# A change to a kernel

A Trainium2 kernel in raw Bass. Each change is traced through the code before it is run; then its result is given, and at the end why.

## The inputs

From the reference program:

~~~python
D_MODEL = 2048
BATCH = 1
SEQ = 512
DEPTH = 1
HEAD_DIM = 128
DN_HEADS = 6
DIL_HEADS = 4
NSA_HEADS = 6
DN_WIDTH = DN_HEADS * HEAD_DIM
DIL_WIDTH = DIL_HEADS * HEAD_DIM
NSA_WIDTH = NSA_HEADS * HEAD_DIM
MIX_WIDTH = DN_WIDTH + DIL_WIDTH + NSA_WIDTH
DN_CONV = 4
DN_CHUNK = 64
DT_MIN = 1e-3
DT_MAX = 1e-1
DIL_PATTERNS = ((128, 1), (512, 4), (2048, 16))
NSA_KV_GROUPS = 2
NSA_Q_PER_KV = NSA_HEADS // NSA_KV_GROUPS
CMP_LEN = 32
CMP_STRIDE = 16
CMP_HIDDEN = 256
SLC_BLOCK = 64
SLC_TOPK = 16
SLC_LOCAL = 2
SLC_Q_BLOCK = 32
WIN = 512
NSA_KV_COLS = 3 * 2 * NSA_KV_GROUPS * HEAD_DIM
NSA_GATE_COLS = 3 * NSA_HEADS
IN_COLS = 3 * DN_WIDTH + DN_WIDTH + 2 * DN_HEADS + 3 * DIL_WIDTH + NSA_WIDTH + NSA_KV_COLS + NSA_GATE_COLS
REL_BUCKETS = 32
REL_MAX_DIST = 2048
N_BIAS_HEADS = DIL_HEADS + NSA_HEADS
D_FF = 5632
FFN_CONV = 3
Q_BLOCK = 128
EPS = 1e-6
NEG = -1e30
kernel_name = 'hybrid_deltanet_dilated_nsa_convffn'
_drawn_inputs = setup_inputs
def setup_inputs(seed: int = 0) -> dict:
    key = jax.random.key(seed)
    ks = jax.random.split(key, 17)
    f32 = jnp.float32
    L = DEPTH
    def nrm(k, shape, scale):
        return jax.random.normal(k, shape, f32) * scale
    dt = jnp.exp(jax.random.uniform(ks[5], (L, DN_HEADS), f32, minval=math.log(DT_MIN), maxval=math.log(DT_MAX)))
    return {
        'x': nrm(ks[0], (BATCH, SEQ, D_MODEL), 1.0),
        'norm1_g': 1.0 + nrm(ks[1], (L, D_MODEL), 0.02),
        'w_in': nrm(ks[2], (L, D_MODEL, IN_COLS), D_MODEL ** -0.5),
        'dn_conv': nrm(ks[3], (L, DN_CONV, 3 * DN_WIDTH), DN_CONV ** -0.5),
        'dn_a_log': jnp.log(jax.random.uniform(ks[4], (L, DN_HEADS), f32, minval=1.0, maxval=16.0)),
        'dn_dt_bias': dt + jnp.log(-jnp.expm1(-dt)),
        'dn_norm_g': 1.0 + nrm(ks[6], (L, HEAD_DIM), 0.02),
        'cmp_pos': nrm(ks[7], (L, 2, CMP_LEN, HEAD_DIM), 0.02),
        'cmp_w1': nrm(ks[8], (L, 2, CMP_LEN * HEAD_DIM, CMP_HIDDEN), (CMP_LEN * HEAD_DIM) ** -0.5),
        'cmp_w2': nrm(ks[9], (L, 2, CMP_HIDDEN, HEAD_DIM), CMP_HIDDEN ** -0.5),
        'w_out': nrm(ks[10], (L, MIX_WIDTH, D_MODEL), MIX_WIDTH ** -0.5),
        'norm2_g': 1.0 + nrm(ks[11], (L, D_MODEL), 0.02),
        'ffn_up': nrm(ks[12], (L, D_MODEL, 2 * D_FF), D_MODEL ** -0.5),
        'ffn_conv': nrm(ks[13], (L, FFN_CONV, 2 * D_FF), FFN_CONV ** -0.5),
        'ffn_down': nrm(ks[14], (L, D_FF, D_MODEL), D_FF ** -0.5),
        'rel_bias': nrm(ks[15], (N_BIAS_HEADS, REL_BUCKETS), 0.2),
        'final_g': 1.0 + nrm(ks[16], (D_MODEL,), 0.02),
    }
def setup_inputs(seed=0):
    import zlib
    import numpy as np
    out = dict(_drawn_inputs(seed))
    spreads = {}
    factors = {'norm1_g': 4.112,
     'dn_norm_g': 7.334,
     'cmp_pos': 64.0,
     'norm2_g': 12.345,
     'final_g': 8.441,
     'rel_bias': 4.345}
    for name, (base, spread) in spreads.items():
        noise = np.random.default_rng([zlib.crc32(name.encode()), seed]).standard_normal(out[name].shape)
        drawn = base * np.exp(spread * noise) if base else spread * noise
        out[name] = jnp.asarray(drawn.astype(out[name].dtype))
    for name, factor in factors.items():
        out[name] = (out[name] * factor).astype(out[name].dtype)
    return out
~~~

## The kernel

This version passes the check below. Parts that the changes do not touch are left out, as marked.

~~~python
import math
from contextlib import ExitStack, contextmanager
from itertools import islice
import numpy as np
import concourse.bass as bass
from concourse import mybir
F32 = mybir.dt.float32
F32R = mybir.dt.float32r
ALU = mybir.AluOpType
ACT = mybir.ActivationFunctionType
AX = mybir.AxisListType
P = 128
SEQ = 512
D_MODEL = 2048
HD = 128
TB = SEQ // P
KT = D_MODEL // P
# ... lines 18 to 22 left out
FT = D_FF // P
GT = 4
N_GROUP = FT // GT
CMP_LEN, CMP_STRIDE, CMP_HID = 32, 16, 256
N_CMP = (SEQ - CMP_LEN) // CMP_STRIDE + 1
# ... lines 28 to 32 left out
QW = 512
# ... lines 34 to 36 left out
YLEN = 1024
# ... lines 38 to 43 left out
N_CST = K_LV + len(LEVELS)
# ... lines 45 to 50 left out
    def at(self, k=0, div=1, scale=1):
        v = scale * ((self.n + k) // div)
        return v if self.reg is None else self.reg * (scale * self.per // div) + v
    def enter(self, reg, per):
        self.reg, self.per, self.first = reg, per, self.n
# ... lines 56 to 68 left out
def program(nc, t):
    with ExitStack() as ctx:
        def sem(name):
            return ctx.enter_context(nc.semaphore(name))
        def sb(c, name, shape, dt=F32):
            return c.enter_context(nc.sbuf_tensor(name, shape, dt))
        h_at = -(-nc.sbuf_base // 128) * 128
# ... lines 76 to 81 left out
        cst = sb(ctx, "cst", [P, N_CST, P])
        eps_t = sb(ctx, "eps_t", [P, 1])
        one_t = sb(ctx, "one_t", [P, 1])
        bank = [ctx.enter_context(nc.psum_tensor(f"bank{i}", [P, QW], F32)) for i in range(8)]
        PB, W = bank[:4], bank[4:]
        ident, ones = cst[:, K_ID, :], cst[:, K_ONE, :]
        ob = [sb(ctx, f"head_out{g}", [P, SEQ]) for g in range(NSA_G)]
        mix_d = nc.dram_tensor("mix_scratch", (KT, P, SEQ), F32).ap()
        row_d = nc.dram_tensor("bias_row", (DIL_H + NSA_H, YLEN), F32)
        rows_d = nc.dram_tensor("bias_rows", (DIL_H + NSA_H, P, YLEN), F32)
# ... lines 92 to 99 left out
        def load_unit(sp):
# ... lines 101 to 104 left out
            src = t["weights"][u, :, :] if sp_u.reg is None else t["weights"][bass.ds(u, 1), :, :]
            if sp_u.reg is not None:
                src = src.rearrange("u p n -> p (u n)")
# ... lines 108 to 139 left out
        dve_chain, act_chain = sem("dve_chain"), sem("act_chain")
# ... lines 141 to 146 left out
        def link(dve, ins):
            step(ins)
            settle(dve)
# ... lines 150 to 157 left out
        def project(pe, pb, kt, tiles=None):
# ... lines 159 to 169 left out
        def filler(pe, units, before=None, first=0, done=0):
# ... lines 171 to 184 left out
        def spread_bias(sp, heads):
            sp.wait_ge(stored, STORED2)
            for h in heads:
                src = bass.AP(tensor=row_d, offset=h * YLEN, ap=[[0, P], [1, YLEN]])
                sp.dma_start(rows_d.ap()[h, :, :], src).then_inc(rows_in, 16)
        def load_table(sp, tab, heads, width):
            sp.wait_ge(rows_in, 16 * (DIL_H + NSA_H))
            for i, h in enumerate(heads):
                src = bass.AP(tensor=rows_d, offset=h * P * YLEN + P - 1, ap=[[YLEN - 1, P], [1, width]])
# ... lines 194 to 297 left out
        with ExitStack() as c2, nc.Block() as block:
# ... lines 299 to 305 left out
            ssq, rms = sb(c2, "dn_ssq", [P, TB]), sb(c2, "dn_rms", [P, TB])
# ... lines 307 to 346 left out
            def cumulate_pe(pe):
                pe.wait_ge(g_ok, 1)
                flat = gr[:].rearrange("p h b -> p (h b)")
# ... lines 350 to 367 left out
            def small_act(act):
# ... lines 369 to 372 left out
                astep(nc.scalar.activation(eb[:], sk[:, :, 0:DN_H].rearrange("p b h -> p h b"), ACT.Exp,
                                           scale=-1.0))
                astep(nc.scalar.activation(gate[:], sk[:, :, 2 * DN_H:].rearrange("p b c -> p c b"), ACT.Exp,
                                           scale=-1.0))
# ... lines 377 to 450 left out
                    m = nc.tensor.transpose(W[0][:, b * P:(b + 1) * P], B["A"][:, b * P:(b + 1) * P], ident)
# ... lines 452 to 459 left out
                        m = nc.tensor.transpose(W[3][:, c], B["T"][:, c], ident)
# ... lines 461 to 466 left out
                        m = nc.tensor.matmul(W[0][:, c], LT[:, lv, c], B["T"][:, c], start=True, stop=True)
# ... lines 468 to 534 left out
            def conv_steps(dve, h):
                link(dve, nc.vector.tensor_copy(cw[:], of_head(cwa, h)))
                for i, n in enumerate(("qp", "kp", "vp")):
# ... lines 538 to 545 left out
                    for k in (1, 2, 3):
                        settle(dve)
                        ins = nc.vector.scalar_tensor_tensor(
# ... lines 549 to 593 left out
            def scale_q(dve, h, part):
                if part < 2:
                    half = slice(part * SEQ // 2, (part + 1) * SEQ // 2)
# ... lines 597 to 631 left out
                link(dve, nc.vector.tensor_tensor(B["A"][:], W[2][:], B["D"][:], ALU.mult))
                nc.vector.tensor_tensor(v3(B["A"][:]), v3(B["A"][:]), bc(hp[:, C_BETA, :], P), ALU.mult)\
                    .then_inc(a_v, 1)
                dve.wait_ge(a_v, h + 1)
                link(dve, nc.vector.tensor_tensor(v3(B["T"][:]), v3(B["A"][:]), c3b(K_M1), ALU.mult))
                nc.vector.tensor_tensor(v3(B["T"][:]), c3b(K_ID), v3(B["T"][:]), ALU.subtract).then_inc(t_v, 1)
# ... lines 638 to 654 left out
                        nc.vector.tensor_tensor(B["T"][:], B["T"][:], W[2][:], ALU.subtract).then_inc(t_v, 1)
# ... lines 656 to 774 left out
        def attend_pe(pe, n, k, q, v, lg, PT, out, start, stop, fill, fills, after=None):
# ... lines 776 to 938 left out
        with ExitStack() as c4, nc.Block() as block:
# ... lines 940 to 949 left out
            pos = sb(c4, "cmp_pos", [P, 2, CMP_LEN])
# ... lines 951 to 987 left out
            def nsa_pe(pe, r, last):
# ... lines 989 to 996 left out
                def group(i):
                    return i // 2, i % 2
# ... lines 999 to 1089 left out
            def take_q(dve, r):
                for g in range(NSA_G):
# ... lines 1092 to 1094 left out
                    src = gate[:, c0:c0 + 3, :] if isinstance(c0, int) else gate[:, bass.ds(c0, 3), :]
                    step(nc.vector.tensor_copy(gs[:, 3 * g:3 * g + 3, :], src))
                settle(dve)
            def nsa_dve(dve, r, last):
# ... lines 1099 to 1110 left out
                for g in range(NSA_G):
                    dve.wait_ge(c_s, 2 * r + g + 1)
                    for b in range(TB):
                        a = TW_DIL - P - P * b + CMP_LEN - 1
                        ins = nc.vector.tensor_tensor(lc[:, g, b, :], W[g][:, b * N_CMP:(b + 1) * N_CMP],
# ... lines 1116 to 1241 left out
            def _(act):
# ... lines 1243 to 1254 left out
                for i in range(2):
                    split_hi(act, W1Q)
                    act.wait_ge(q_used, Q_CMP + W1Q * (i + 1))
                    nc.scalar.activation(hm[i][:], PB[2 + i][0:NC2, 0:CMP_HID], ACT.Gelu_apprx_tanh).then_inc(cm_a, 1)
# ... lines 1259 to 1263 left out
            def _(dve):
# ... lines 1265 to 1269 left out
                def blocks(i):
                    for g in range(NSA_G):
                        for a in range(2):
                            src = lg[:, 2 * i + g, CMP_STRIDE * a:CMP_STRIDE * (a + N_CMP)]\
                                .rearrange("p (c l) -> p c l", l=CMP_STRIDE)
                            dst = cb[:, CMP_STRIDE * a:CMP_STRIDE * (a + 1), g * N_CMP:(g + 1) * N_CMP]\
                                .rearrange("p l c -> p c l")
                            pp = pos[:, i, None, CMP_STRIDE * a:CMP_STRIDE * (a + 1)].to_broadcast([P, N_CMP, CMP_STRIDE])
                            ins = nc.vector.tensor_tensor(dst, src, pp, ALU.add)
# ... lines 1279 to 1282 left out
                def blocks_lo(i):
                    dve.wait_ge(cb_a, i + 1)
                    nc.vector.tensor_tensor(cb_lo[i], cb, cb_hi[i].bitcast(F32), ALU.subtract).then_inc(cb_l, 1)
                    dve.wait_ge(cb_l, i + 1)
                for u in range(UNITS):
                    if u in K_UNITS:
                        dve.wait_ge(q_used, Q4 - 12 + 4 * (u + 1))
                        nc.vector.tensor_tensor(KV_DST[u], PB[u % 4][:], r_row[:], ALU.mult).then_inc(kx_ev, 1)
# ... lines 1291 to 1321 left out
        CG = D_MODEL // QW
        HALF = SEQ // 2
        FAR, FARQ = 4, 4 * FFN_UNIT
        STEPQ, N_STEP = 18, CG * (N_GROUP - 1)
        c5 = ctx.enter_context(ExitStack())
        x1 = sb(c5, "x1_t", [P, KT, SEQ])
        f_hi, f_lo = sb(c5, "w_hi_far", [P, FAR, QW], F32R), sb(c5, "w_lo_far", [P, FAR, QW], F32R)
        blk = sb(c5, "w_raw_far", [P, 5, 2 * QW])
        raw_far.append(blk[:, 0:4, :].rearrange("p (s x) n -> p s (x n)", s=2))
        BX11, BX12, BX21, BX22, BD = (blk[:, i, :] for i in range(5))
        g_at = nc.sbuf_base
        g = sb(c5, "ffn_g", [P, 7, 2, SEQ], F32R)
# ... lines 1334 to 1352 stand in the diff
        Q5 = Q_HEAD + 8 * (NSA_R - 1)
        def far_hi(act, src):
            if act_q.n >= FARQ + FAR:
                act.wait_ge(q_used, act_q.at(1 - FAR))
            nc.scalar.activation(f_hi[:, act_q.n % FAR, :], src, ACT.Copy).then_inc(hi_done, 1)
            act_q.n += 1
        def far_lo(dve, src):
            dve.wait_ge(hi_done, dve_q.at(1))
            s = dve_q.n % FAR
            nc.vector.tensor_tensor(f_lo[:, s, :], src, f_hi[:, s, :].bitcast(F32), ALU.subtract).then_inc(lo_done, 1)
            dve_q.n += 1
        def unit_hi(act, n=1):
            for _ in range(n):
                act.wait_ge(raw_in[(act_q.n // 4) % 2], act_q.at(8, div=8, scale=16))
                far_hi(act, raw_quarter(act_q))
        def unit_lo(dve, n=1):
# ... lines 1369 to 1378 stand in the diff
            nc.scalar.activation(sq[:], x1[:, d, :], ACT.Square).then_inc(sq_a, 1)
        def add_square(dve, d):
            dve.wait_ge(sq_a, d + 1)
            dve.wait_ge(ss_v, d + 1)
            nc.vector.tensor_tensor(ssq[:], ssq[:], sq[:], ALU.add).then_inc(ss_v, 1)
        def residual(dve, d):
            dve.wait_ge(q_used, Q5 + (4 * (d + 1) if d > 1 else 10 + d))
            nc.vector.tensor_tensor(x1[:, d, :], x1[:, d, :], PB[d % 4][:], ALU.add).then_inc(wo_free, 1)
            dve.wait_ge(wo_free, 4 + d + 1)
        with nc.Block() as block:
            @block.sync
            def _(sp):
                for c in range(CG):
# ... lines 1392 to 1398 stand in the diff
            def _(pe):
                for u, kt in WO_FRONT[len(WO_EARLY):]:
# ... lines 1401 to 1407 left out
            def _(act):
# ... lines 1409 to 1418 left out
                act.wait_ge(g2_in, 48)
# ... lines 1420 to 1423 left out
            def _(dve):
# ... lines 1425 to 1428 left out
                nc.vector.memset(ssq[:], 0.0).then_inc(ss_v, 1)
# ... lines 1430 to 1439 left out
                dve.wait_ge(g2_in, 48)
                for d in range(H2A):
                    h2_low(dve, d)
        Q7 = Q5 + 16 * CG
        assert Q7 == FARQ
        QS = Q7 + 8 * GT
        QF = QS + STEPQ * N_STEP
        class Step:
            def __init__(self, k):
                self.k = k
            def at(self, mult, off):
                return mult * self.k + off
            def group(self):
                return self.k // CG + 1
        def g_tile(group, j):
            return g[:, 6 if j == 3 else 3 * (group % 2) + j, :, :]
# ... lines 1456 to 1461 left out
        LAST = (piece(BX11, 0), piece(BX11, 1), piece(BX12, 0), piece(BX12, 1),
                piece(BX21, 0), piece(BX21, 1), piece(BX22, 0), piece(BX22, 1),
                piece(BD, 0), piece(BD, 1), piece(BX11, 0), piece(BX11, 1),
# ... lines 1465 to 1477 stand in the diff
            SQ_SUMMED, SQ_SLOTS = KT - 4, 8
            OUT_PIECES = (*((d, d + 2) for d in range(0, KT - 2, 2)), (KT - 2, KT - 1), (KT - 1, KT))
            def fin_square(d):
                k = d % SQ_SLOTS
                return w_raw[:, k // 4, k % 4 * SEQ:(k % 4 + 1) * SEQ]
            rms_ps, rms_root, rms_ok, fin_v, out_s = (sem(f"rms_{n}") for n in "sum_ps root2 ok2 scaled out".split())
            def first_up_pe(pe):
                for u in range(2 * GT):
                    if u < 4:
                        pe.wait_ge(wo_free, 4 + KT - 4 + u + 1)
                    else:
                        pe.wait_ge(sc_v, u - 3)
                    for kt in range(KT):
                        s = pe_q.n % FAR
                        if u == 0:
                            pe.wait_ge(h2_v, kt + 1)
                        if kt % 4 == 0:
# ... lines 1495 to 1518 stand in the diff
                s = pe_q.n % FAR
                pe.wait_ge(lo_done, pe_q.at(1))
                if st.k % CG == 0:
                    pe.wait_ge(gl_v, st.at(1, kt + 1))
                x = g_tile(group, kt)
                for b in range(4):
                    if kt == 0:
                        pe.wait_ge(dn_free, st.at(4, b + 1))
                    for n, (w, part) in enumerate(((f_hi, 0), (f_lo, 0), (f_hi, 1))):
                        m = nc.tensor.matmul(W[b][:], w[:, s, b * P:(b + 1) * P], x[:, part, :],
                                             start=(kt == 0 and n == 0), stop=(kt == GT - 1 and n == 2))
                    if ends and kt == GT - 1 and b < 3:
                        m.then_inc(dn_ps, 1)
# ... lines 1532 to 1560 stand in the diff
                one = 16 * (2 if late else 1)
                two = 32 if late else 0
# ... lines 1563 to 1568 left out
                elif n == 5:
                    act.wait_ge(s_v, st.at(4, 2))
                elif n == 9:
                    act.wait_ge(in_db, st.at(32, IN0 + two + 16))
                elif n == 10:
                    act.wait_ge(s_v, st.at(4, 3))
                elif n == 12:
                    act.wait_ge(in_da, st.at(32, IN0 + two + 32))
                elif n == 13:
                    act.wait_ge(s_v, st.at(4, 4))
# ... lines 1579 to 1585 left out
            def last_hi(act, n):
                if n in LAST_READY:
                    signal, times = LAST_READY[n]
# ... lines 1589 to 1598 stand in the diff
                    return st.at(STEPQ, QS + n)
# ... lines 1600 to 1637 stand in the diff
                nc.vector.tensor_tensor(us[v], us[v], r2[:], ALU.mult).then_inc(sc_v, 1)
            def conv_up(dve, v, done, group, j):
# ... lines 1640 to 1649 stand in the diff
                dve.wait_ge(conv_v7, n + n)
                nc.vector.tensor_tensor(cg, cg, cv, ALU.mult).then_inc(prod_v, 1)
            def gate_lo(dve, n, group, j):
                dve.wait_ge(gh_a, n)
                dve.wait_ge(prod_v, n)
                x = g_tile(group, j)
                nc.vector.tensor_tensor(x[:, 1, :], cg, x[:, 0, :].bitcast(F32), ALU.subtract).then_inc(gl_v, 1)
            def down_add(dve, st, b):
                d = 4 * (st.k % CG) + b
                dve.wait_ge(q_used, st.at(STEPQ, QS + 16))
                dve.wait_ge(dn_free, st.at(4, 4 + b))
                nc.vector.tensor_tensor(x1[:, d, :], x1[:, d, :], W[b][:], ALU.add).then_inc(dn_free, 1)
            def first_sum(dve, st):
                dve.wait_ge(in_x21, st.at(16, IN0 + 16))
                dve.wait_ge(in_x22, st.at(16, IN0 + 16))
                nc.vector.tensor_tensor(BX21, BX21, BX22, ALU.add).then_inc(s_v, 1)
            def second_sum(dve, st):
                dve.wait_ge(s_v, st.at(4, 1))
                dve.wait_ge(in_x11, st.at(16, IN0 + 16))
                dve.wait_ge(lo_done, st.at(STEPQ, QS + 2))
                nc.vector.tensor_tensor(BX11, BX21, BX11, ALU.subtract).then_inc(s_v, 1)
            def fourth_sum(dve, st):
                dve.wait_ge(s_v, st.at(4, 2))
                dve.wait_ge(lo_done, st.at(STEPQ, QS + 4))
                nc.vector.tensor_tensor(BX12, BX12, BX11, ALU.subtract).then_inc(s_v, 1)
# ... lines 1675 to 1680 stand in the diff
                up, j = st.k // CG + 1, st.k % CG
                pup, pj = (up, j - 1) if j else (up - 1, GT - 1)
                prev = Step(st.k - 1)
                def add(b):
                    if before:
                        down_add(dve, prev, b)
                add(1)
                step_lo(dve, 4)
# ... lines 1689 to 1694 stand in the diff
                step_lo(dve, 6)
                step_lo(dve, 7)
# ... lines 1697 to 1702 left out
                dve.wait_ge(silu7, st.at(1, 4))
                dve.wait_ge(conv_v7, st.at(2, 8))
                nc.vector.tensor_tensor(cg, cg, cv, ALU.mult).then_inc(prod_v, 1)
# ... lines 1706 to 1712 stand in the diff
                step_lo(dve, 13)
                if not before:
                    t_low(dve, T3, 1, t3f[:, 1])
                gate_lo(dve, st.at(1, 4), pup, pj)
                step_lo(dve, 14)
# ... lines 1718 to 1734 stand in the diff
                if nxt is not None:
                    first_sum(dve, nxt)
                    step_lo(dve, 21)
                    second_sum(dve, nxt)
                else:
                    down_add(dve, st, 1)
# ... lines 1741 to 1768 stand in the diff
            @block.sync
            def _(sp):
                load_units(sp, FFN_UNIT + 2 * GT)
                src = t["ffn"]
                def load(dst, row, a, n, signal):
                    s = src[row, :, a * QW:(a + n) * QW] if isinstance(row, int) else \
                        src[bass.ds(row, 1), :, a * QW:(a + n) * QW].rearrange("u p n -> p (u n)")
                    sp.dma_start(dst, s).then_inc(signal, 16)
# ... lines 1777 to 1779 left out
                load(BX11, 0, 0, 2, in_x11)
                load(BX12, 0, 2, 2, in_x12)
# ... lines 1782 to 1794 stand in the diff
                    load(BX12, s + 1, 2, 2, in_x12)
                    split(13)
# ... lines 1797 to 1804 left out
                load(BX11, N_STEP, 10, 2, in_x11)
                sp.wait_ge(lo_done, QF + 4)
                load(BX12, N_STEP + 1, 0, 2, in_x12)
                sp.wait_ge(lo_done, QF + 6)
                load(BX21, N_STEP + 1, 2, 2, in_x21)
                for a, e in OUT_PIECES:
                    sp.wait_ge(fin_v, e)
                    sp.dma_start(t["out"][:, a:e, :], x1[:, a:e, :]).then_inc(out_s, 16)
                sp.wait_ge(out_s, 16 * len(OUT_PIECES))
            @block.tensor
            def _(pe):
                first_up_pe(pe)
                pe.wait_ge(t_lo, 6)
                for k in range(N_STEP):
                    step_pe(pe, Step(k))
                for c in range(CG):
# ... lines 1821 to 1833 stand in the diff
                    .then_inc(h2_a, 1)
            def between_act(act, j, half, n):
                if (j, half) == (0, 1):
                    t1_first(act, 2 * n)
                    t1_first(act, 2 * n + 1)
# ... lines 1839 to 1848 stand in the diff
                if (j, half) == (0, 1):
                    t1_raw(dve, 2 * n)
                    t1_raw(dve, 2 * n + 1)
                elif (j, half) == (1, 0):
                    t2_raw(dve, 2 * n)
                    t2_raw(dve, 2 * n + 1)
                elif (j, half) == (1, 1):
                    t4_raw(dve, 2 * n)
# ... lines 1857 to 1866 stand in the diff
            @block.scalar
            def _(act):
# ... lines 1869 to 1872 left out
                for j in range(GT):
                    for n in range(4):
                        unit_hi(act, 1)
                        between_act(act, j, 0, n)
# ... lines 1877 to 1883 stand in the diff
                    tap(act, 0, 0, j)
                    for n in range(4):
                        if j < GT - 1:
# ... lines 1887 to 1890 left out
                    act.wait_ge(conv_v7, 2 * j + 1)
                    nc.scalar.activation(cg, cg, ACT.Silu).then_inc(silu7, 1)
                    if j < GT - 1:
                        act.wait_ge(sc_v, 2 * j + 2)
                        tap(act, 1, 0, j)
                        act.wait_ge(prod_v, j + 1)
                        nc.scalar.activation(g_tile(0, j)[:, 0, :], cg, ACT.Copy).then_inc(gh_a, 1)
                act.wait_ge(q_used, QS)
                act.wait_ge(cp_a, 5)
                copy_out(act, uv, PB[3][:])
                act.wait_ge(h2_v, KT + 32)
                for a in range(2):
                    t_high(act, T3, a, t3f[:, a])
                for k in range(N_STEP):
                    step_act(act, Step(k))
                st = Step(N_STEP)
                act.wait_ge(sc_v, st.at(2, 8))
                tap(act, 1, N_GROUP - 1, GT - 1)
                last_hi(act, 4)
                act.wait_ge(prod_v, st.at(1, 4))
                nc.scalar.activation(g_tile(N_GROUP - 1, GT - 1)[:, 0, :], cg, ACT.Copy).then_inc(gh_a, 1)
                for n in range(5, 8):
                    last_hi(act, n)
                for d in range(KT):
# ... lines 1915 to 1917 left out
                    act.wait_ge(dn_free, 4 + 4 * N_STEP + d + 1)
                    if d >= SQ_SLOTS:
                        act.wait_ge(ss_v, KT + 1 + d - SQ_SLOTS + 1)
                    nc.scalar.activation(fin_square(d), x1[:, d, :], ACT.Square).then_inc(sq_a, 1)
                act.wait_ge(rms_ps, 2)
                nc.scalar.activation(r2[:], PB[0][:], ACT.Sqrt, bias=eps_t[:], scale=1.0 / D_MODEL).then_inc(rms_root, 1)
            def square_sum(dve, d):
                dve.wait_ge(sq_a, KT + d + 1)
                if d:
                    dve.wait_ge(ss_v, KT + 1 + d)
                    nc.vector.tensor_tensor(ssq[:], ssq[:], fin_square(d), ALU.add).then_inc(ss_v, 1)
                else:
                    nc.vector.tensor_copy(ssq[:], fin_square(d)).then_inc(ss_v, 1)
            @block.vector
            def _(dve):
                dve.sem_inc(dn_free, 4)
                residual(dve, KT - 1)
# ... lines 1935 to 1941 stand in the diff
                        between_dve(dve, j, 0, n)
                    if j == 0:
# ... lines 1944 to 1947 left out
                    nc.vector.tensor_tensor(ug, PB[2 * (j % 2)][:], r2[:], ALU.mult).then_inc(sc_v, 1)
                    conv_up(dve, 0, 2 * j + 1, 0, j)
                    if j < GT - 1:
# ... lines 1951 to 1954 left out
                        nc.vector.tensor_tensor(uv, PB[2 * (j % 2) + 1][:], r2[:], ALU.mult).then_inc(sc_v, 1)
# ... lines 1956 to 1958 left out
                    else:
                        dve.sem_inc(cp_a, 5)
                        dve.sem_inc(c_v, 1)
# ... lines 1962 to 1966 left out
                dve.wait_ge(cp_a, 6)
                dve.sem_inc(c_v, 2)
                for k in range(N_STEP):
                    step_dve(dve, Step(k), Step(k + 1) if k < N_STEP - 1 else None, k > 0)
# ... lines 1971 to 1976 stand in the diff
                far_lo(dve, LAST[4])
                gate_lo(dve, st.at(1, 4), N_GROUP - 1, GT - 1)
                for n in range(5, 8):
                    far_lo(dve, LAST[n])
                for c in range(CG):
                    if 0 < c < CG - 1:
                        for n in range(4):
                            far_lo(dve, LAST[4 * c + 4 + n])
                    for b in range(4):
                        if b < 3:
                            dve.wait_ge(dn_ps, 3 * c + b + 1)
                        else:
                            dve.wait_ge(q_used, QF + 4 * (c + 1))
                        dve.wait_ge(dn_free, 4 + 4 * N_STEP + 4 * c + b)
                        dst = x1[:, 4 * c + b, :]
                        nc.vector.tensor_tensor(dst, dst, W[b][:], ALU.add).then_inc(dn_free, 1)
                        if 0 < 4 * c + b < SQ_SUMMED:
                            square_sum(dve, 4 * c + b - 1)
                    if c == CG - 2:
# ... lines 1996 to 1999 left out
                for d in range(KT):
                    nc.vector.scalar_tensor_tensor(x1[:, d, :], x1[:, d, :], fg[:, d:d + 1], r2[:], ALU.mult, ALU.mult)\
# ... lines 2002 to 2009 left out
def constant_tiles():
# ... lines 2011 to 2020 left out
    for n, b in enumerate(LEVELS):
        out[:, K_LV + n] = level(b).T
# ... lines 2023 to 2032 left out
def stream(w_in, cmp_w1, w_out, ffn_up, ffn_down):
# ... lines 2034 to 2043 left out
        for part in range(4):
            columns(w_in, part * dn_w + h * HD)
    for h in range(DIL_H):
        for part in range(3):
# ... lines 2048 to 2082 left out
    last = np.concatenate(units[len(ups):], axis=1)
# ... lines 2084 to 2111 left out
        "cst": constant_tiles(),
# ... lines 2113 to 2122 left out
~~~

## The check

Each version is built for the chip and then run in the instruction-level simulator with its race detector on. The run must end, and the outputs must be finite and agree with the reference within bounds. A version can fail by a data race, a semaphore race, a deadlock, NaN or inf, wrong values, a read of memory that it has not written, or a refusal by the build. The simulator fills memory that was never written with NaN and refuses most reads of bytes that still belong to an earlier tile.

## Change 1, to the kernel above

~~~diff
--- before.py
+++ after.py
@@ -1334,19 +1334,19 @@
         t3_at = g_at + 3 * 2 * SEQ * 4
         t3f = nc.alloc_sbuf_tensor_at("t3_raw", [P, 2, 4, HALF], F32, offset=t3_at)
         g2, fg = sb(c5, "n2_g", [P, KT]), sb(c5, "fin_g", [P, KT])
-        fw = sb(c5, "ffn_w", [P, N_GROUP, 6 * GT])
-        y = nc.alloc_sbuf_tensor_at("y_parts", [P, 7, 2, 4, SEQ], F32R, offset=h_at)
-        t1f, t2f, t4f = (nc.alloc_sbuf_tensor_at(f"t{n}_raw", [P, 2, 4, SEQ], F32, offset=h_at + 8 * 4 * HALF * pos)
+        fwg = sb(c5, "ffn_wg", [P, 2, 6 * GT])
+        p5, ones_f = sb(c5, "ffn_p5", [P, HALF]), sb(c5, "ffn_ones", [P, P])
+        y = nc.alloc_sbuf_tensor_at("y_parts", [P, 14, 4, 2, HALF], F32R, offset=h_at)
+        t1f, t2f, t4f = (nc.alloc_sbuf_tensor_at(f"t{n}_raw", [P, 2, 4, 2, HALF], F32, offset=h_at + 8 * 4 * HALF * pos)
                          for n, pos in ((1, 6), (2, 10), (4, 12)))
         Y11, Y12, Y21, Y22, T1, T2, T3, T4 = (8, 0), (9, 1), (2, 4), (3, 5), (6, 7), (10, 11), (9, 1), (12, 13)
         PAIR_AT = (8, 0, 2, 4)
         H2A = GT
         def h2(d, part):
             a = PAIR_AT[d // 4]
-            return y[:, a // 2, part, d % 4, :]
-        def y_part(pos, part, kt=None):
-            h = slice(pos % 2 * HALF, pos % 2 * HALF + HALF)
-            return y[:, pos // 2, part, :, h] if kt is None else y[:, pos // 2, part, kt, h]
+            return y[:, a:a + 2, d % 4, part, :]
+        def pair3(ap):
+            return ap.rearrange("p (a n) -> p a n", a=2)
         ssq, sq = ob
         xr_in, g2_in, wo_free, h2_a, h2_v, sq_a, ss_v = (
             sem(n) for n in ("xr_in", "n2_g_in", "wo_free", "h2_a", "h2_v", "x1_sq", "x1_ss"))
@@ -1369,10 +1369,10 @@
             for _ in range(n):
                 far_lo(dve, raw_quarter(dve_q))
         def h2_high(act, d):
-            nc.scalar.activation(h2(d, 0), x1[:, d, :], ACT.Copy, scale=g2[:, d:d + 1]).then_inc(h2_a, 1)
+            nc.scalar.activation(h2(d, 0), pair3(x1[:, d, :]), ACT.Copy, scale=g2[:, d:d + 1]).then_inc(h2_a, 1)
         def h2_low(dve, d):
             dve.wait_ge(h2_a, d + 1)
-            nc.vector.scalar_tensor_tensor(h2(d, 1), x1[:, d, :], g2[:, d:d + 1], h2(d, 0).bitcast(F32),
+            nc.vector.scalar_tensor_tensor(h2(d, 1), pair3(x1[:, d, :]), g2[:, d:d + 1], h2(d, 0).bitcast(F32),
                                            ALU.mult, ALU.subtract).then_inc(h2_v, 1)
         def square(act, d):
             act.wait_ge(ss_v, d + 1)
@@ -1392,7 +1392,7 @@
                     sp.dma_start(x1[:, 4 * c:4 * c + 4, :], t["x_t"][:, 4 * c:4 * c + 4, :]).then_inc(xr_in, 16)
                 sp.dma_start(g2[:], t["g2"]).then_inc(g2_in, 16)
                 sp.dma_start(fg[:], t["final_g"]).then_inc(g2_in, 16)
-                sp.dma_start(fw[:], t["ffn_conv"]).then_inc(g2_in, 16)
+                sp.dma_start(fwg[:], t["ffn_conv"][:, 0:2, :]).then_inc(g2_in, 16)
                 load_units(sp, FFN_UNIT)
                 load_unit(sp)
             @block.tensor
@@ -1465,13 +1465,13 @@
                 piece(BX12, 0), piece(BX12, 1), piece(BX21, 0), piece(BX21, 1))
         with ExitStack() as c7, nc.Block() as block:
             cg, cv = ob[0][:], ob[1][:]
-            flat = cst[:].rearrange("p c n -> p (c n)")
-            ug, uv, p5 = flat[:, 2 * P:6 * P], flat[:, 6 * P:10 * P], flat[:, 10 * P:12 * P]
+            flat = cst[:].rearrange("p (x c) n -> p x (c n)", c=2)
+            ug, uv, low = (cst[:, 4 * i:4 * i + 4, :].rearrange("p c n -> p (c n)") for i in range(3))
+            UG1_LOW, UV1_LOW, UV0_LOW = flat[:, 1:6:4, :], flat[:, 3:6:2, :], flat[:, 2:5:2, :]
             us = (ug, uv)
             r2 = r_row
-            fwg = sb(c7, "ffn_wg", [P, 2, 2, 3, GT])
-            (sc_v, conv_v7, tap_a, silu7, prod_v, gh_a, gl_v, dn_free, dn_ps, taps_v, s_v, cp_a, c_v, t_hi, t_lo) = (
-                sem(f"ffn_{n}") for n in ("scaled conv tap silu prod g_hi g_lo down_free down_ps taps "
+            (sc_v, conv_v7, tap_a, silu7, prod_v, gh_a, gl_v, dn_free, dn_ps, taps_in, s_v, cp_a, c_v, t_hi, t_lo) = (
+                sem(f"ffn_{n}") for n in ("scaled conv tap silu prod g_hi g_lo down_free down_ps taps_in "
                                           "sums copied corner t_hi t_lo").split())
             in_x11, in_x12, in_x21, in_x22, in_da, in_db = block_in
             IN0 = 16
@@ -1495,24 +1495,32 @@
                             pe.wait_ge(lo_done, pe_q.at(1))
                         k = slice(kt % 4 * P, (kt % 4 + 1) * P)
                         for n, (w, part) in enumerate(((f_hi, 0), (f_lo, 0), (f_hi, 1))):
-                            m = nc.tensor.matmul(PB[u % 4][:], w[:, s, k], h2(kt, part),
+                            m = nc.tensor.matmul(pair3(PB[u % 4][:]), w[:, s, k], h2(kt, part),
                                                  start=(kt == 0 and n == 0), stop=(kt == KT - 1 and n == 2))
                         if kt % 4 == 3:
                             m.then_inc(q_used, 1)
                             pe_q.n += 1
                     if u == 0:
                         pe.wait_ge(ss_v, KT + 1)
-                        nc.tensor.matmul(W[0][:], ones, ssq[:], start=True, stop=True).then_inc(rms_ps, 1)
-            def product_pe(pe, out, moving, fresh, done):
+                        nc.tensor.matmul(W[0][:], ones_f[:], ssq[:], start=True, stop=True).then_inc(rms_ps, 1)
+            def product_pe(pe, bank, moving, wide, fresh, fresh_low, done):
+                both, main, low = bank[:], bank[:, 0:HALF], bank[:, HALF:]
                 for half in range(2):
                     s = pe_q.n % FAR
                     pe.wait_ge(lo_done, pe_q.at(1))
                     for kt in range(4):
-                        k = slice(kt * P, (kt + 1) * P)
-                        for n, (w, part) in enumerate(((f_hi, 0), (f_lo, 0), (f_hi, 1))):
-                            m = nc.tensor.matmul(out, w[:, s, k], y_part(moving[half], part, kt),
-                                                 start=(fresh and half == 0 and kt == 0 and n == 0),
-                                                 stop=(done and half == 1 and kt == 3 and n == 2), skip_group_check=True)
+                        w_h, w_l = (w[:, s, kt * P:(kt + 1) * P] for w in (f_hi, f_lo))
+                        x = y[:, moving[half], kt]
+                        first, last = half == 0 and kt == 0, done and half == 1 and kt == 3
+                        new, new_low = fresh and first, fresh_low and first
+                        if wide and new == new_low:
+                            nc.tensor.matmul(both, w_h, x.rearrange("p h n -> p (h n)"),
+                                             start=new, stop=last, skip_group_check=True)
+                        else:
+                            nc.tensor.matmul(main, w_h, x[:, 0, :], start=new, stop=False, skip_group_check=True)
+                            nc.tensor.matmul(low if wide else main, w_h, x[:, 1, :],
+                                             start=new_low, stop=False, skip_group_check=True)
+                        m = nc.tensor.matmul(main, w_l, x[:, 0, :], start=False, stop=last, skip_group_check=True)
                     m.then_inc(q_used, 1)
                     pe_q.n += 1
             def down_quarter_pe(pe, st, group, kt, ends=False):
@@ -1532,29 +1540,32 @@
                 m.then_inc(q_used, 1)
                 pe_q.n += 1
             def step_pe(pe, st):
-                A, Bk, C = PB[st.k % 2][:, 0:HALF], PB[2][:, 0:HALF], PB[3][:, 0:HALF]
+                A, Bk, C = PB[st.k % 2], PB[2], PB[3]
                 down = st.k // CG
                 pe.wait_ge(cp_a, st.at(5, 1))
-                product_pe(pe, A, Y11, True, False)
+                product_pe(pe, A, Y11, False, True, False, False)
                 pe.wait_ge(c_v, st.at(3, 1))
-                product_pe(pe, Bk, Y21, True, True)
+                product_pe(pe, Bk, Y21, True, True, True, True)
                 down_quarter_pe(pe, st, down, 0)
                 pe.wait_ge(cp_a, st.at(5, 7))
-                product_pe(pe, A, T2, False, False)
+                product_pe(pe, A, T2, True, False, True, False)
                 pe.wait_ge(c_v, st.at(3, 2))
-                product_pe(pe, C, T1, True, False)
+                product_pe(pe, C, T1, False, True, False, False)
                 down_quarter_pe(pe, st, down, 1)
                 pe.wait_ge(cp_a, st.at(5, 9))
-                product_pe(pe, C, Y22, False, True)
+                product_pe(pe, C, Y22, True, False, True, True)
                 down_quarter_pe(pe, st, down, 2)
                 pe.wait_ge(t_lo, 8)
                 pe.wait_ge(cp_a, st.at(5, 8))
-                product_pe(pe, A, T3, False, False)
+                product_pe(pe, A, T3, True, False, False, False)
                 down_quarter_pe(pe, st, down, 3)
                 pe.wait_ge(cp_a, st.at(5, 10))
-                product_pe(pe, A, T4, False, True)
+                product_pe(pe, A, T4, True, False, False, True)
+            def tap_of(group, v, k, j):
+                n = (v * 3 + k) * GT + j
+                return fwg[:, group % 2, n:n + 1]
             def tap(act, v, group, j):
-                nc.scalar.activation((cg, cv)[v], us[v], ACT.Copy, scale=fwg[:, group % 2, v, 2, j:j + 1]).then_inc(tap_a, 1)
+                nc.scalar.activation((cg, cv)[v], us[v], ACT.Copy, scale=tap_of(group, v, 2, j)).then_inc(tap_a, 1)
             def step_hi(act, st, j):
                 n = j % STEPQ
                 late = STEPQ if j >= STEPQ else 0
@@ -1589,10 +1600,12 @@
                     per_step = 2 if signal in (in_da, in_db) else 1
                     act.wait_ge(signal, IN0 + 16 * (per_step * N_STEP + times))
                 far_hi(act, LAST[n])
+            def halves(bank):
+                return bank[:].rearrange("p (h n) -> p h n", h=2)
             def copy_out(act, dst, src):
                 nc.scalar.activation(dst, src, ACT.Copy).then_inc(cp_a, 1)
             def step_act(act, st):
-                A, C = PB[st.k % 2][:, 0:HALF], PB[3][:, 0:HALF]
+                A, C = PB[st.k % 2], PB[3]
                 up, j = st.k // CG + 1, st.k % CG
                 pup, pj = (up, j - 1) if j else (up - 1, GT - 1)
                 def q(n):
@@ -1600,38 +1613,39 @@
                 step_hi(act, st, 4)
                 step_hi(act, st, 5)
                 act.wait_ge(q_used, q(2))
-                copy_out(act, ug[:, 0:HALF], A)
+                copy_out(act, ug[:, 0:HALF], A[:, 0:HALF])
                 step_hi(act, st, 6)
                 act.wait_ge(sc_v, st.at(2, 8))
                 tap(act, 1, pup, pj)
                 for n in (7, 8, 9, 10):
                     step_hi(act, st, n)
                 act.wait_ge(q_used, q(7))
-                copy_out(act, ug[:, HALF:], A)
+                copy_out(act, UG1_LOW, halves(A))
                 step_hi(act, st, 11)
                 step_hi(act, st, 12)
                 act.wait_ge(q_used, q(9))
                 act.wait_ge(c_v, st.at(3, 3))
-                copy_out(act, p5, C)
+                copy_out(act, p5[:], C[:, 0:HALF])
                 act.wait_ge(prod_v, st.at(1, 4))
                 nc.scalar.activation(g_tile(pup, pj)[:, 0, :], cg, ACT.Copy).then_inc(gh_a, 1)
                 for n in (13, 14, 15, 16):
                     step_hi(act, st, n)
-                if j == 0:
-                    act.wait_ge(taps_v, st.group() + 1)
+                if j == 0 and up > 1:
+                    act.wait_ge(taps_in, 16 * (up - 1))
                 act.wait_ge(sc_v, st.at(2, 9))
                 act.wait_ge(gl_v, st.at(1, 4))
                 tap(act, 0, up, j)
                 step_hi(act, st, 17)
                 step_hi(act, st, 18)
                 act.wait_ge(q_used, q(15))
-                copy_out(act, uv[:, HALF:], A)
+                act.wait_ge(c_v, st.at(3, 5))
+                copy_out(act, UV1_LOW, halves(A))
                 act.wait_ge(conv_v7, st.at(2, 9))
                 nc.scalar.activation(cg, cg, ACT.Silu).then_inc(silu7, 1)
                 for n in (19, 20, 21):
                     step_hi(act, st, n)
                 act.wait_ge(q_used, q(18))
-                copy_out(act, uv[:, 0:HALF], A)
+                copy_out(act, UV0_LOW, halves(A))
             def step_lo(dve, j):
                 far_lo(dve, SOURCES[j % STEPQ])
             def scale_up(dve, v):
@@ -1640,10 +1654,9 @@
                 dst, u = (cg, cv)[v], us[v]
                 dve.wait_ge(sc_v, done)
                 dve.wait_ge(tap_a, done)
-                taps = fwg[:, group % 2, v]
-                link(dve, nc.vector.scalar_tensor_tensor(dst[:, 1:SEQ], u[:, 0:SEQ - 1], taps[:, 1, j:j + 1],
+                link(dve, nc.vector.scalar_tensor_tensor(dst[:, 1:SEQ], u[:, 0:SEQ - 1], tap_of(group, v, 1, j),
                                                          dst[:, 1:SEQ], ALU.mult, ALU.add))
-                nc.vector.scalar_tensor_tensor(dst[:, 2:SEQ], u[:, 0:SEQ - 2], taps[:, 0, j:j + 1],
+                nc.vector.scalar_tensor_tensor(dst[:, 2:SEQ], u[:, 0:SEQ - 2], tap_of(group, v, 0, j),
                                                dst[:, 2:SEQ], ALU.mult, ALU.add).then_inc(conv_v7, 1)
             def product_gate(dve, n):
                 dve.wait_ge(silu7, n)
@@ -1675,6 +1688,8 @@
             def third_sum(dve, st):
                 dve.wait_ge(lo_done, st.at(STEPQ, QS + 9))
                 nc.vector.tensor_tensor(BX21, BX22, BX11, ALU.subtract).then_inc(s_v, 1)
+            def added(dve, dst, src):
+                link(dve, nc.vector.tensor_tensor(dst, dst, src, ALU.add))
             def corner(dve, dst, src):
                 nc.vector.tensor_tensor(dst, dst, src, ALU.add).then_inc(c_v, 1)
             def step_dve(dve, st, nxt, before=True):
@@ -1689,6 +1704,8 @@
                 add(2)
                 dve.wait_ge(cp_a, st.at(5, 6))
                 dve.wait_ge(c_v, st.at(3, 3))
+                if before:
+                    added(dve, uv, low)
                 scale_up(dve, 1)
                 step_lo(dve, 5)
                 add(3)
@@ -1706,7 +1723,8 @@
                 step_lo(dve, 11)
                 dve.wait_ge(q_used, st.at(STEPQ, QS + 4))
                 dve.wait_ge(cp_a, st.at(5, 7))
-                corner(dve, ug[:, 0:HALF], PB[2][:, 0:HALF])
+                added(dve, ug[:, 0:HALF], PB[2][:, 0:HALF])
+                corner(dve, ug[:, 0:HALF], PB[2][:, HALF:])
                 step_lo(dve, 12)
                 if not before:
                     t_low(dve, T3, 0, t3f[:, 0])
@@ -1718,17 +1736,19 @@
                 step_lo(dve, 15)
                 dve.wait_ge(q_used, st.at(STEPQ, QS + 12))
                 dve.wait_ge(cp_a, st.at(5, 8))
-                corner(dve, ug[:, HALF:], PB[3][:, 0:HALF])
+                added(dve, ug[:, HALF:], low[:, HALF:])
+                added(dve, ug[:, HALF:], PB[3][:, 0:HALF])
+                corner(dve, ug[:, HALF:], PB[3][:, HALF:])
                 dve.wait_ge(c_v, st.at(3, 5))
                 scale_up(dve, 0)
                 step_lo(dve, 16)
-                if j == 0:
-                    tap_copy(dve, st.group(), up)
+                if j == 0 and up > 1:
+                    dve.wait_ge(taps_in, 16 * (up - 1))
                 conv_up(dve, 0, st.at(2, 9), up, j)
                 step_lo(dve, 17)
                 step_lo(dve, 18)
                 dve.wait_ge(cp_a, st.at(5, 10))
-                corner(dve, uv[:, HALF:], p5)
+                corner(dve, uv[:, HALF:], p5[:])
                 step_lo(dve, 19)
                 down_add(dve, st, 0)
                 step_lo(dve, 20)
@@ -1741,28 +1761,24 @@
                     down_add(dve, st, 2)
                     step_lo(dve, 21)
                     down_add(dve, st, 3)
-            def tap_copy(dve, group, parity):
-                dst = fwg[:, parity % 2].rearrange("p v k j -> p (v k j)")
-                nc.vector.tensor_copy(dst, fw[:, group, :]).then_inc(taps_v, 1)
-                dve.wait_ge(taps_v, group + 1)
             T_ORDER = {T1: 0, T2: 1, T4: 2, T3: 3}
             def t_high(act, T, a, src):
-                nc.scalar.activation(y_part(T[a], 0), src, ACT.Copy).then_inc(t_hi, 1)
+                nc.scalar.activation(y[:, T[a], :, 0, :], src, ACT.Copy).then_inc(t_hi, 1)
             def t_low(dve, T, a, src):
                 dve.wait_ge(t_hi, 2 * T_ORDER[T] + a + 1)
-                nc.vector.tensor_tensor(y_part(T[a], 1), src, y_part(T[a], 0).bitcast(F32), ALU.subtract).then_inc(t_lo, 1)
+                nc.vector.tensor_tensor(y[:, T[a], :, 1, :], src, y[:, T[a], :, 0, :].bitcast(F32), ALU.subtract).then_inc(t_lo, 1)
             def t_raw(dve, d, col, dst, minus):
                 nc.vector.scalar_tensor_tensor(dst, x1[:, d, col:col + HALF], g2[:, d:d + 1], minus, ALU.mult, ALU.subtract)\
                     .then_inc(h2_v, 1)
             def t1_raw(dve, k):
                 dve.wait_ge(h2_a, KT + k + 1)
-                t_raw(dve, k, HALF, t1f[:, 1, k % 4, k // 4 * HALF:(k // 4 + 1) * HALF], t2f[:, 0, k % 4, k // 4 * HALF:(k // 4 + 1) * HALF])
+                t_raw(dve, k, HALF, t1f[:, k // 4, k % 4, 1, :], t2f[:, k // 4, k % 4, 0, :])
             def t2_raw(dve, k):
                 dve.wait_ge(h2_v, KT + k + 1)
-                t_raw(dve, 8 + k, HALF, t2f[:, 1, k % 4, k // 4 * HALF:(k // 4 + 1) * HALF], t1f[:, 1, k % 4, k // 4 * HALF:(k // 4 + 1) * HALF])
+                t_raw(dve, 8 + k, HALF, t2f[:, k // 4, k % 4, 1, :], t1f[:, k // 4, k % 4, 1, :])
             def t4_raw(dve, k):
                 dve.wait_ge(h2_v, KT + 8 + k + 1)
-                t_raw(dve, 8 + k, 0, t4f[:, 1, k % 4, k // 4 * HALF:(k // 4 + 1) * HALF], t2f[:, 1, k % 4, k // 4 * HALF:(k // 4 + 1) * HALF])
+                t_raw(dve, 8 + k, 0, t4f[:, k // 4, k % 4, 1, :], t2f[:, k // 4, k % 4, 1, :])
             def t3_raw(dve, k):
                 dve.wait_ge(h2_a, KT + 8 + k + 1)
                 t_raw(dve, 8 + k, HALF, t3f[:, k // 4, k % 4, :], t3f[:, k // 4, k % 4, :])
@@ -1782,13 +1798,17 @@
                 sp.wait_ge(lo_done, QS)
                 load(BX21, 0, 4, 2, in_x21)
                 load(BX22, 0, 6, 2, in_x22)
-                with sp.Fori(0, N_STEP) as s:
+                for s in range(N_STEP):
                     def split(n):
                         sp.wait_ge(lo_done, s * STEPQ + (QS + n))
                     split(5)
                     load(piece(BD, 0), s, 10, 1, in_da)
                     sp.wait_ge(s_v, s * 4 + 4)
                     load(BX11, s + 1, 0, 2, in_x11)
+                    if s % CG == 1 and s // CG + 2 < N_GROUP:
+                        group = s // CG + 2
+                        sp.wait_ge(conv_v7, 8 * (group - 1))
+                        sp.dma_start(fwg[:, group % 2, :], t["ffn_conv"][:, group, :]).then_inc(taps_in, 16)
                     split(10)
                     load(piece(BD, 1), s, 11, 1, in_db)
                     split(12)
@@ -1821,13 +1841,13 @@
                     for kt in range(GT):
                         down_quarter_pe(pe, Step(N_STEP + c), N_GROUP - 1, kt, True)
                 pe.wait_ge(ss_v, KT + 1 + SQ_SUMMED)
-                nc.tensor.matmul(PB[0][:], ones, ssq[:], start=True, stop=False)
+                nc.tensor.matmul(PB[0][:], ones_f[:], ssq[:], start=True, stop=False)
                 for d in range(SQ_SUMMED, KT):
                     pe.wait_ge(sq_a, KT + d + 1)
-                    m = nc.tensor.matmul(PB[0][:], ones, fin_square(d), start=False, stop=(d == KT - 1))
+                    m = nc.tensor.matmul(PB[0][:], ones_f[:], fin_square(d), start=False, stop=(d == KT - 1))
                 m.then_inc(rms_ps, 1)
             def t1_first(act, k):
-                nc.scalar.activation(t2f[:, 0, k % 4, k // 4 * HALF:(k // 4 + 1) * HALF], x1[:, k, 0:HALF], ACT.Copy, scale=g2[:, k:k + 1])\
+                nc.scalar.activation(t2f[:, k // 4, k % 4, 0, :], x1[:, k, 0:HALF], ACT.Copy, scale=g2[:, k:k + 1])\
                     .then_inc(h2_a, 1)
             def t3_first(act, k):
                 nc.scalar.activation(t3f[:, k // 4, k % 4, :], x1[:, k, HALF:], ACT.Copy, scale=g2[:, k:k + 1])\
@@ -1839,10 +1859,10 @@
                 elif (j, half) == (2, 0):
                     T = (T1, T2)[n // 2]
                     act.wait_ge(h2_v, KT + 24)
-                    t_high(act, T, n % 2, (t1f, t2f)[n // 2][:, 1, :, n % 2 * HALF:(n % 2 + 1) * HALF])
+                    t_high(act, T, n % 2, (t1f, t2f)[n // 2][:, n % 2, :, 1, :])
                 elif (j, half) == (2, 1):
                     if n < 2:
-                        t_high(act, T4, n, t4f[:, 1, :, n * HALF:(n + 1) * HALF])
+                        t_high(act, T4, n, t4f[:, n, :, 1, :])
                     t3_first(act, 2 * n)
                     t3_first(act, 2 * n + 1)
             def between_dve(dve, j, half, n):
@@ -1857,10 +1877,10 @@
                     t4_raw(dve, 2 * n + 1)
                 elif (j, half) == (2, 0):
                     T = (T1, T2)[n // 2]
-                    t_low(dve, T, n % 2, (t1f, t2f)[n // 2][:, 1, :, n % 2 * HALF:(n % 2 + 1) * HALF])
+                    t_low(dve, T, n % 2, (t1f, t2f)[n // 2][:, n % 2, :, 1, :])
                 elif (j, half) == (2, 1):
                     if n < 2:
-                        t_low(dve, T4, n, t4f[:, 1, :, n * HALF:(n + 1) * HALF])
+                        t_low(dve, T4, n, t4f[:, n, :, 1, :])
                 elif (j, half) == (3, 0):
                     t3_raw(dve, 2 * n)
                     t3_raw(dve, 2 * n + 1)
@@ -1877,7 +1897,6 @@
                     if j == 0:
                         act.wait_ge(rms_ps, 1)
                         nc.scalar.activation(r2[:], W[0][:], ACT.Sqrt, bias=eps_t[:], scale=1.0 / D_MODEL).then_inc(rms_root, 1)
-                        act.wait_ge(taps_v, 1)
                     else:
                         act.wait_ge(gl_v, j)
                     act.wait_ge(sc_v, 2 * j + 1)
@@ -1935,7 +1954,7 @@
                 for d in range(H2A, KT):
                     h2_low(dve, d)
                 add_square(dve, KT - 1)
-                tap_copy(dve, 0, 0)
+                link(dve, nc.vector.memset(ones_f[:], 1.0))
                 for j in range(GT):
                     for n in range(4):
                         unit_lo(dve, 1)
@@ -1971,6 +1990,7 @@
                 st = Step(N_STEP)
                 dve.wait_ge(cp_a, st.at(5, 6))
                 dve.wait_ge(c_v, st.at(3, 3))
+                added(dve, uv, low)
                 scale_up(dve, 1)
                 conv_up(dve, 1, st.at(2, 8), N_GROUP - 1, GT - 1)
                 product_gate(dve, st.at(1, 4))
~~~

### Trace

1. Hunks in order.
- Setup: `fw` is dropped. `fwg` becomes `[P, 2, 24]`, and `p5` and `ones_f` are new. `y` becomes `[P, 14, 4, 2, HALF]`, t1f/t2f/t4f gain a half axis, and `h2` and `pair3` change.
- h2_high/h2_low: operands go through `pair3`.
- Load: `fwg` is loaded with groups 0 and 1.
- Views: ug, uv and low are cst tiles 0-3, 4-7 and 8-11, with strided views of `flat`. `taps_v` becomes `taps_in`.
- PE: the first-up matmul uses `pair3`, the sum uses `ones_f`, and `product_pe` and `step_pe` are rewritten over PB banks.
- ACT: copies read whole banks as two halves, and tap waits change.
- DVE: `added` calls, changed corners, and no `tap_copy`.
- t_* helpers are re-indexed.
- Sync: a Python loop plus tap loads.
- Final sum uses `ones_f`; DVE sets `ones_f`.

2. Layout of `y`. Bytes per partition: 7\*2\*4\*512\*4 = 114688 before, 14\*4\*2\*256\*4 = 114688 after. One position is 4\*2\*256\*4 = 8192 bytes, and `8 * 4 * HALF * pos` = 8192\*pos. So t1f starts at position 6 and covers positions 6 and 7, since its shape [2,4,2,256] is 16384 bytes. t2f covers 10-11 and t4f covers 12-13. `h2(d, part)` takes two positions, one kt and one part, shape [P,2,256]; `pair3(x1[:, d, :])` has the same shape. The layout closes.

3. Does splitting T1 in place destroy its source? Raw T1 is in part 1 of each position (`t1f[:, k // 4, k % 4, 1, :]`). `t_high` writes part 0, and `t_low` writes part 1 from the same elements. Part 0 of t2f holds the `t1_first` values, read by `t1_raw`; `t_high` waits `h2_v >= KT + 24`, which covers t1_raw, t2_raw and t4_raw. The 24 increments are 8 + 8 + 8, so this closes.

4. Views of cst. `flat` has rows of 256 columns: ug is rows 0,1; uv is rows 2,3; low is rows 4,5. `1:6:4` gives rows 1 and 5 (ug high, low high). `3:6:2` gives 3 and 5. `2:5:2` gives 2 and 4. Each pairs with `halves(bank)` = [P,2,256], main first. The definition of K_LV is left out, so the evenness of N_CST needed by the rearrange cannot be checked here. The old view reached `12 * P`, so twelve tiles exist.

5. `ones` is tile K_ONE in cst, and ug now takes tiles 0-3. Both ones matmuls move to `ones_f`. Its writer is `link(dve, nc.vector.memset(ones_f[:], 1.0))`, after `add_square(dve, KT - 1)`. The reader waits `ss_v >= KT + 1`. The first memset of ssq gives 1 and sixteen add_squares give 17 = KT + 1, so that wait is met before the memset. Does `lo_done` order the read instead? PE waits `lo_done` for four quarters of u=0. If those come from the `unit_lo` calls after the memset, the link's settle orders it. If they were split in the preceding block (lines 1430 to 1439, left out), nothing does. `step_dve` starts at `step_lo(dve, 4)`, so 36 quarters past Q7 are needed, and the loops plausibly hold 32, with `load_unit(sp)` already fetching one FFN unit early. That makes an early split likely, but the deciding lines are left out. It stays an open possible race.

6. Tap loads. The old loads covered all 11 groups; now groups 0 and 1 arrive under g2_in 48 (three DMAs of 16). The reload occurs at s % 4 == 1: s=1 loads group 2 into slot 0 after `conv_v7 >= 8`. Group 0 makes two conv_ups per j, the last of its eight being finished in step 0 (`conv_up(dve, 1, st.at(2, 8)...)` waits sc_v 8). Each conv_up adds one to conv_v7, so 8 means all of group 0's taps are read. The tap_a wait inside conv_up covers the ACT reads. Group 2 is first used at k=4, where `taps_in >= 16 * (up - 1)` with up=2 asks for 16. The next load is group 3 at s=5, waiting conv_v7 16. Could its increments meet the wait for 16 early? At s=5 it starts only after group 1 is complete, which is past step 4, whose tap and DVE wait came before those convs. Last: s=33, group 10, wait 72. At up=10, taps_in 144 = 9\*16. Closes.

7. Accumulation in bank A = PB[k % 2] for step 0. `product_pe(pe, A, Y11, False, True, False, False)`: not wide, so the first matmul is `main` with start=True. That clears the written-bits of the whole bank, sets those of columns 0-255, and the rest accumulate in main. Result: main = P(Y11), low bits clear. ACT copies main to `ug[:, 0:HALF]` after q(2).

8. `product_pe(pe, A, T2, True, False, True, False)`: wide, fresh False, fresh_low True. At half 0, kt 0: first=True, new=False, new_low=True. They differ, so the else branch runs:
- `nc.tensor.matmul(main, w_h, x[:, 0, :], start=new...)`, start=False: main += w_h·x_hi.
- `nc.tensor.matmul(low if wide else main, w_h, x[:, 1, :], start=new_low...)`, start=True, on columns 256-511 of the same bank.
- `m = nc.tensor.matmul(main, w_l, x[:, 0, :], start=False...)`.
Does the second start reach main? The Trainium skill's PSUM page states that first_mm clears the bits of the whole 2 KiB bank over the quadrants written, whichever bytes the matmul writes. Main and low share one 2 KiB bank (512 fp32), and all 128 partitions are written. So main's bits are clear when the third matmul arrives, and it overwrites main with w_l·x_hi.

9. Size of the loss: main's P(Y11) and the w_h·x_hi term of T2's kt 0 are gone. From kt 1 on new == new_low == False, and accumulation continues on the damaged sum. ACT then copies `halves(A)` into UG1_LOW after q(7), so `ug[:, HALF:]` lacks the whole Y11 product. T3 and T4 accumulate on the same A, so both uv halves inherit the loss. Nothing raises an error, and skip_group_check=True turns the group check off.

10. Bank C: Y11-like start with T1 (`False, True, False, False`), then `product_pe(pe, C, Y22, True, False, True, True)` has the same new=False, new_low=True. P(T1) is overwritten in main. Bank Bk with Y21 has fresh == fresh_low == True and takes the `both` branch, where one start covers both halves; then `main, w_l` accumulates on set bits. That bank is right.

11. T3 and T4 on A: new == new_low == False, `both` accumulates in main and low, whose bits are set. No further clear occurs there.

12. Low-half bookkeeping: PE waits `cp_a st.at(5, 7)` before T2, cp_a 8 before T3 and cp_a 10 before T4; ACT's UV1_LOW waits `c_v st.at(3, 5)`, so low's high half is read by DVE before being rewritten. UG1_LOW of step k+1 itself waits only q(7); but before that copy, in the same step, `added(dve, uv, low)` leads to `scale_up(dve, 1)`, and ACT waits `sc_v st.at(2, 8)` first. Closes.

13. Ranking. The clear in steps 8 and 10 happens on every schedule, in all 40 steps, and removes leading terms of ten of the eleven FFN groups. The values stay finite. The `ones_f` read in step 5 would be met earlier, as a data race, but it rests on lines left out. The forecast is finite wrong outputs, with a race report as the second possibility.

Verdict before the run: it gives wrong values (chance of passing: 9 in 100).

### Result

The version failed with a data race.

~~~text
RaceCondition: Single-core race (core 0)
READ(ffn_ones) without proper synchronization with prior op WRITE(ffn_ones) which is DVE instruction #1162, but this READ is only synchronized with DVE instructions through #1161.
Prior Instruction I-21170 : DVE Memset out=[dt.float32@ffn_ones_set:[[128, 128], [1, 128]]] mode=Const constant=1065353216  update:S[dve_chain]++1
Current Instruction I-9224 :  PE Matmult wait:S[x1_ss]>=17 out=[dt.float32@bank4_set:[[512, 128], [1, 512]]] in=[dt.float32@head_out0_set:[[512, 128], [1, 512]], dt.float32@ffn_ones_set:[[128, 128], [1, 128]]] start_tensor_calc=True stop_tensor_calc=True tile_size=(128, 128) tile_position=(0, 0)  update:S[rms_sum_ps]++1
~~~

## Trying a fix

Step 5 left this open: PE's matmul waits `x1_ss` >= 17 and reads `ffn_ones` while DVE memset #1162 follows synchronized #1161. The memset must precede the counted `add_square`. Steps 8 and 10 hold too: `start=new_low` clears main's bits, so that start goes as well.

~~~diff
--- before.py
+++ after.py
@@ -1514,5 +1514,5 @@
                         first, last = half == 0 and kt == 0, done and half == 1 and kt == 3
                         new, new_low = fresh and first, fresh_low and first
-                        if wide and new == new_low:
+                        if wide:
                             nc.tensor.matmul(both, w_h, x.rearrange("p h n -> p (h n)"),
                                              start=new, stop=last, skip_group_check=True)
@@ -1954,6 +1954,6 @@
                 for d in range(H2A, KT):
                     h2_low(dve, d)
+                link(dve, nc.vector.memset(ones_f[:], 1.0))
                 add_square(dve, KT - 1)
-                link(dve, nc.vector.memset(ones_f[:], 1.0))
                 for j in range(GT):
                     for n in range(4):
~~~

The memset now completes before the increment that brings `ss_v` to 17, so PE's existing wait covers it; no count changes. T2 and Y22 now take the `both` matmul with start=False: main accumulates, and low overwrites because the bank's opening start left its bits clear. The risk is that the simulator clears bits only over written columns, leaving low stale, or that the early stop hid another race in the steps. Chance of passing: 68 in 100.

The patched version passed the check.

The pass confirms that moving the memset ahead of the last `add_square` cures the race, and the change is kept; the patched version was not run on a chip. The `if wide:` edit was not tested alone, so the run does not prove that it was needed. It leaves `fresh_low` deciding nothing: every call that is not wide passes False, so the argument and `low` could go.

## Why change 1 failed

A read on one engine is ordered behind a write on another only when a signal that it waits for comes after that write. The rule is the one in the message; the settle in `link` holds back DVE alone. Before the change the sum read `ones`, a constant tile in `cst`, so DVE filled nothing here.

The second rule is the whole-bank clear that step 8 takes from the PSUM page: a start on one half of a bank opens the other half anew. Before, the products of a step used only the first half of each of these banks, with one start per bank.

A chip is exposed to the race too. The Trainium skill's overview calls unsynchronized concurrent access to the same memory a real hazard. PE could multiply by bytes not yet set to 1.0 and give a wrong `r2` (not run).

The trace in hindsight. Step 5 found the exact pair and saw that the `ss_v` wait is met before the memset, then left it open. Step 13 granted that it would be met first, yet ranked it second.

A count would have made the early split firmer. Eight units need 32 quarters before `QS`. The printed ACT loop gives 4 × 4 `unit_hi` calls, and likely 3 × 4 more under `if j < GT - 1`, whose body is left out: 28. Four, likely those of unit 0, would then be split in the preceding block. If DVE mirrors this, the `lo_done` waits of u = 0 are met before the memset.

Step 6 reaches a sound end by a false reason. Group 1's last conv comes early in step 4, before that step's `taps_in` waits, so `conv_v7 >= 16` alone does not put the load past them. What puts it past the wait on DVE is `split(5)` at s = 5, since its `lo_done` value is reached only in step 5. An increment ordered after those that a `wait_ge` counted is safe, so the wait on ACT is safe as well.

Steps 8 to 10 hold by the code and the PSUM page, but the failing run stopped before them, so no run showed those wrong values.

To carry over. When a constant moves to a new buffer filled at run time, check that at least one value that the reader waits for can be reached only after the fill has completed. A wait that can be met before the fill does not order the read behind it.
